# A change to a kernel

A Trainium2 kernel in raw Bass. Each change is traced through the code before it is run; then its result is given, and at the end why.

## The inputs

From the reference program:

~~~python
D_MODEL = 1024
BATCH = 1
SEQ = 128
DEPTH = 2
DEC_BATCH = 1
DEC_SEQ = 512
PAST_LEN = 128
GRID_W = 64
HEAD_DIM = 64
H_A = 4
H_B = 8
H_C = 8
KV_C = 2
NA_KH = 8
NA_KW = 16
ROPE_THETA = 10000.0
N_EXPERTS = 16
N_GROUPS = 4
EXPERTS_PER_GROUP = N_EXPERTS // N_GROUPS
TOP_K = 2
D_EXPERT = 256
Q_BLOCK = 128
N_BRANCH = 3
BRANCH_W = H_B * HEAD_DIM
LN_EPS = 1e-5
RMS_EPS = 1e-6
IN_SPLITS = (2 * H_A * HEAD_DIM, 2 * H_A * HEAD_DIM, H_A * 2 * HEAD_DIM,
             H_B * HEAD_DIM, H_B * HEAD_DIM, H_B * HEAD_DIM,
             H_C * HEAD_DIM, KV_C * HEAD_DIM, KV_C * HEAD_DIM)
V_PIECES = (2, 5, 8)
kernel_name = 'hybrid_diffusion_parallel_mixer_step'
~~~

The reference program's inputs, by name, type and shape:

~~~text
x_prompt: float32 [1, 128, 1024]
x_sample: float32 [1, 512, 1024]
c: float32 [1, 1024]
cache_a_k: float32 [1, 2, 128, 2, 4, 64]
cache_a_v: float32 [1, 2, 128, 4, 128]
cache_b_k: float32 [1, 2, 128, 8, 64]
cache_b_v: float32 [1, 2, 128, 8, 64]
cache_c_k: float32 [1, 2, 128, 2, 64]
cache_c_v: float32 [1, 2, 128, 2, 64]
c_ctx: float32 [1024]
w_mod: float32 [2, 1024, 6144]
b_mod: float32 [2, 6144]
w_in: float32 [2, 1024, 3840]
w_gate: float32 [2, 1024, 3072]
b_gate: float32 [2, 3072]
lam: float32 [2, 4, 64]
a_subln: float32 [2, 128]
rpb: float32 [2, 8, 15, 31]
c_qnorm: float32 [2, 64]
c_knorm: float32 [2, 64]
w_br: float32 [2, 3, 512, 1024]
w_o: float32 [2, 1024, 1024]
ln_g: float32 [2, 2, 1024]
ln_b: float32 [2, 2, 1024]
w_router: float32 [1024, 16]
router_bias: float32 [16]
moe_w1: float32 [2, 16, 1024, 256]
moe_w3: float32 [2, 16, 1024, 256]
moe_w2: float32 [2, 16, 256, 1024]
~~~

## The kernel

This version passes the check below. Parts that the changes do not touch are left out, as marked.

~~~python
import math
import numpy as np
import concourse.bass as bass
from concourse import mybir
from contextlib import ExitStack
D = 1024
KB = D // 128
DEPTH = 2
LAT = 4
NT = LAT + 1
CTX = LAT
TOK = NT * 128
LTOK = LAT * 128
HD = 64
NE = 16
DE = 256
GRID_W, ROWS, NA_KW = 64, 8, 16
GW = GRID_W // LAT
LN_EPS, RMS_EPS = 1e-5, 1e-6
ALPHA = (2.0 * DEPTH) ** 0.25
SLOTS = 6
ITEMS = 17
SLOT_COUNT = ITEMS + 1
TAIL_FILL = (0, 0, 8)
FILL = (
    ((4, 6, 0),) + 16 * ((0, 4, 3),) + ((0, 6, 0),),
    ((4, 6, 0),) + 16 * ((0, 4, 3),) + ((0, 6, 0),),
    ((0, 4, 0),) + 8 * ((0, 3, 4), (0, 3, 3)) + ((0, 4, 0),),
)
PIECE = 2048
FAR = -1e30
MOD_FIRST, MOD_LATER = (0, 1, 2, 3), (4, 5, 6, 7, 8, 9, 10, 11)
CHUNKS = {0: (0, 1, 2), 1: (3, 4, 5), 2: (6, 7)}
CHUNK_TYPE = ("q", "k", "v", "q", "k", "v", "q", "kv")
def piece_order():
    order = []
    for br in range(3):
        for c in CHUNKS[br]:
            order += [("mod", MOD_LATER[c], 0), ("mod", MOD_LATER[c], 1)]
            order += [("in", c, 0)] + [("in", c, 1)] * (c < 7)
        order += [("gate", br, q) for q in range(4)]
        order += [("br", br, mg) for mg in range(2)]
    order += [("o", n, h) for n in range(2) for h in range(2)]
    for e in range(NE):
        order += [("w1", e), ("w3", e), ("w2", e)]
    return order
BLOCKS = TOK // 128
EXTRA = (2 * TOK - 1) // 128
MOD_PIECES = [("mod", cg, hf) for cg in MOD_FIRST for hf in range(2)]
PIECES = piece_order()
WALL = MOD_PIECES + PIECES
NM, NP = len(MOD_PIECES), len(PIECES)
AHEAD = 2
POOL_GATES, POOL_OFFSETS = 2, NT - 2
OPEN_AT = NT + 2 - len(MOD_FIRST)
PIECES += [("w1", NE), ("w3", NE), ("w2", NE)]
NB = NE + 1
MOE0 = WALL.index(("w1", 0))
def loads_by(i):
    return i // SLOTS + (i % SLOTS >= AHEAD)
def key_tiles(br, r):
    return list(range(max(r - 1, 0), min(r + 2, LAT))) if br == 1 else list(range(LAT))
def values_at(br, r):
    tiles = key_tiles(br, r)
    return [5] + tiles if br == 1 and r % 2 == 1 else tiles + [5]
def lat(i):
    return divmod(i - 1, 4)
def chunks(br, i):
    if i == 0:
        return 1 if br == 0 else 2
    return (1, 2, 3)[br]
def unit_done(i):
    return i // 4 if i % 4 == 0 else None
def build_kernel(nc, A, OUT):
    f32, bf16, u32, i32 = mybir.dt.float32, mybir.dt.bfloat16, mybir.dt.uint32, mybir.dt.int32
    ALU, ACT, AX = mybir.AluOpType, mybir.ActivationFunctionType, mybir.AxisListType
    ctx = ExitStack()
    def sb(name, shape):
        return ctx.enter_context(nc.sbuf_tensor(name, shape, f32))
    sems = []
    def sem(name):
        s = ctx.enter_context(nc.semaphore(name))
        sems.append(s)
        return s
    with ctx:
        ring = sb("ring", [128, SLOTS, PIECE])
        hT = sb("hT", [128, KB, TOK])
        zT = sb("zT", [128, KB, TOK])
        ident = sb("ident", [128, 128])
        sel = sb("sel", [128, 2])
        cosT = sb("cosT", [128, LAT, HD])
        sinT = sb("sinT", [128, LAT, HD])
        mask = sb("mask", [128, LAT, 3 * GW])
        cs = sb("cs", [128, KB, 32])
        half = sb("half", [128, 16])
        wr = sb("wr", [128, KB, NE])
        rbias = sb("rbias", [128, NE])
        eidx = sb("eidx", [128, NE])
        par = sb("par", [128, 48 + 24 + 128 + 64 + 64 + 256 + 2])
        bmod, bgate = par[:, 0:48], par[:, 48:72]
        subln, qnw, knw = par[:, 72:200], par[:, 200:264], par[:, 264:328]
        lam, laminit = par[:, 328:584], par[:, 584:586]
        nlam = sb("nlam", [128, 1])
        modcol = sb("modcol", [128, 48, 2])
        gsm = sb("gsm", [128, 2, 512])
        lt = ctx.enter_context(nc.sbuf_tensor("lt", [128, 128], bf16))
        ones = ctx.enter_context(nc.sbuf_tensor("ones", [128, 128], bf16))
        tokid = ctx.enter_context(nc.sbuf_tensor("tokid", [128, NT, 2], bf16))
        selbf = ctx.enter_context(nc.sbuf_tensor("selbf", [128, NT, NE], bf16))
        iota1 = sb("iota1", [128, 128])
        ebase = sb("ebase", [128, 2, NE])
        idx = ctx.enter_context(nc.sbuf_tensor("idx", [128, NE + 1], u32))
        yrow = ctx.enter_context(nc.sbuf_tensor("yrow", [128, 2, NT], u32))
        ovi = ctx.enter_context(nc.sbuf_tensor("ovi", [128, EXTRA + 1], i32))
        small_i = sb("small_i", [128, 2])
        nmax = sb("nmax", [128, 16])
        rsum = sb("rsum", [128, 16])
        rinv = sb("rinv", [128, 32])
        cmax, csum, cinv = sb("cmax", [128, 8]), sb("csum", [128, 8]), sb("cinv", [128, 8])
        cratio = sb("cratio", [128, 4])
        ratio = sb("ratio", [128, 2])
        small = sb("small", [128, 64])
        R = sb("R", [128, 26112])
        def area(start, size):
            return R[:, start:start + size]
        QT = area(0, 2560).rearrange("p (b t) -> p b t", b=4)
        KT = area(2560, 3072).rearrange("p (s t) -> p s t", s=4)
        V = area(5632, 3072).rearrange("p (t e) -> p t e", t=6)
        P = area(8704, 2560).rearrange("p (s a k) -> p s a k", s=2, a=2)
        oT = area(11264, 2560).rearrange("p (b t) -> p b t", b=4)
        PT = area(13824, 1280).rearrange("p (a k) -> p a k", a=2)
        modraw = area(14336, 512)
        MB = area(15104, 3072).rearrange("p (s k) -> p s k", s=2)
        WB = area(18176, 768).rearrange("p (s r u) -> p s r u", s=2, r=ROWS)
        SG = area(18944, 5120).rearrange("p (m t) -> p m t", m=KB)
        tok = area(24064, 1024).rearrange("p (s k) -> p s k", s=2)
        tmpA, tmpB = area(25088, 512), area(25600, 512)
        x = area(0, 5120).rearrange("p (t n) -> p t n", t=NT)
        rows = area(5120, 6144).rearrange("p (a n) -> p a n", a=6)
        rowsB = area(18944, 2048).rearrange("p (a n) -> p a n", a=2)
        SH = area(15872, 2048).rearrange("p (v n) -> p v n", v=2)
        SC = area(24064, 2048).rearrange("p (v n) -> p v n", v=2)
        G1 = area(13824, 2048).rearrange("p (v n) -> p v n", v=2)
# ... lines 144 to 149 left out
        ovq = area(12960, 6 * 64).rearrange("p (a c) -> p a c", a=6)
        ovt = area(13824, 2 * EXTRA * 64).rearrange("p (a j c) -> p a j c", a=2, j=EXTRA)
        G2 = area(15872, 2048).rearrange("p (v n) -> p v n", v=2)
        zf = zT[:].rearrange("p k t -> p (k t)")
        xg = zf[:, 0:3072].rearrange("p (s n) -> p s n", s=3)
        xgT = zf[:, 3072:5120].rearrange("p (s k t) -> p s k t", s=2, k=KB)
        ysb = area(18944, 2048).rearrange("p (s n) -> p s n", s=2)
        he = area(23040, 512).rearrange("p (s m t) -> p s m t", s=2, m=2)
        sig = area(23552, 256).rearrange("p (m t) -> p m t", m=2)
        hot = area(23808, 640).bitcast(bf16).rearrange("p (s t n) -> p s t n", s=2, t=NT)
        Y1 = zf.rearrange("p (t n) -> p t n", t=NT)
        Y2 = area(20480, 5120).rearrange("p (t n) -> p t n", t=NT)
        ps = ctx.enter_context(nc.psum_tensor("ps", [128, 8, 512], f32))
        def flat(bank, n):
            return ps[:, bank:bank + 2, :].rearrange("p b n -> p (b n)")[:, 0:n]
        sg = [zT[:], SG, SG]
        score_all = ps[:, 0:4, :].rearrange("p b n -> p (b n)")
        pair_score = score_all[:, 0:1792].rearrange("p (a n) -> p a n", a=2)[:, :, 0:640]
        bank_score = score_all.rearrange("p (a n) -> p a n", a=2)[:, :, 0:512]
        y_init = ctx.enter_context(nc.semaphore("output_rows_filled"))
        full = [sem(f"piece_loaded_{s}") for s in range(SLOTS)]
        freed = sem("pieces_used")
        consts_in, cs_in, sel_in = sem("constants_loaded"), sem("conditions_loaded"), sem("selector_loaded")
        par_in = sem("layer_parameters_loaded")
        cache_k_in, cache_v_in = sem("cache_k_loaded"), sem("cache_v_loaded")
        bias_in = sem("bias_loaded")
        x_in, rows_in = sem("x_loaded"), sem("rows_loaded")
        x_out, new_k_out, new_v_out = sem("x_stored"), sem("new_k_stored"), sem("new_v_stored")
        pe_mod, pe_ext = sem("mod_rows_summed"), sem("mod_columns_summed")
        pe_xT, pe_acc, pe_tp = sem("x_transposed"), sem("projected"), sem("qk_transposed")
        pe_first = sem("first_keys_scored")
        pe_score, pe_pt, pe_pv = sem("scores_ready"), sem("probs_transposed"), sem("values_mixed")
        pe_at = sem("diff_out_transposed")
        pe_gate, pe_br, pe_y = sem("gate_ready"), sem("branch_ready"), sem("y_ready")
        pe_rt, pe_h, pe_e = sem("router_ready"), sem("hidden_ready"), sem("expert_ready")
        v_chain = sem("dve_chain")
        a_mod, a_hT, a_copy, a_qk = sem("mod_rows_kept"), sem("hT_ready"), sem("unit_copied"), sem("qk_kept")
        a_exp, a_pt, a_oT, a_sg = sem("exp_ready"), sem("probsT_kept"), sem("diff_oT_kept"), sem("sigmoid_ready")
        a_rt, a_esg = sem("router_sigmoid"), sem("expert_sigmoid")
        a_gs, mrow_out = sem("mod_rows_summed_kept"), sem("mod_rows_stored")
        g_in, g2_in = sem("modulation_rows_loaded"), sem("second_gate_loaded")
        h_out, y_out = [sem("expert_inputs_stored_0"), sem("expert_inputs_stored_1")], [sem("expert_outputs_stored_0"), sem("expert_outputs_stored_1")]
        xg_in = [sem(f"tokens_gathered_{s}") for s in range(3)]
        yt_in = [sem(f"outputs_gathered_{t}") for t in range(NT)]
        a_xg, a_y, a_ln = sem("expert_input_kept"), sem("expert_output_kept"), sem("x_scaled")
        a_w, pe_rank, pe_idx, pe_xg = sem("first_output_weighed"), sem("ranks_counted"), sem("slots_filled"), sem("tokens_transposed")
        v_h2, v_rt, v_hot, v_idx, v_nmr = sem("h2_ready"), sem("chosen_ready"), sem("slot_onehot_ready"), sem("slot_tokens_ready"), sem("mean_ready")
        v_yrow, v_ov = sem("output_rows_ready"), sem("extra_blocks_ready")
        v_mod, v_unit, v_bias, v_max = sem("mod_columns_ready"), sem("unit_normed"), sem("scores_moved"), sem("max_ready")
        v_rinv, v_prow, v_oev, v_anorm = sem("rinv_ready"), sem("probs_normed"), sem("o_kept"), sem("diff_out_normed")
        v_sq, v_z, v_G, v_ln = sem("squares_summed"), sem("z_ready"), sem("gate_rows_kept"), sem("x_normed")
        v_lnv, v_he = sem("variance_ready"), sem("expert_hidden_kept")
        v_sum, g_gated = sem("outputs_summed"), sem("outputs_gated")
        v_gain, g_x = sem("gain_applied"), sem("offset_added")
        v_lam, v_x = sem("lambda_dots"), sem("x_final")
        a_lam = sem("lambda_exps")
        g_rs, g_mb, g_zero = sem("rstd_ready"), sem("bias_masked"), sem("kT_zeroed")
        all_sems = range(sems[0].num, sems[-1].num + 1)
        class Chain:
            def __init__(self, eng):
                self.eng, self.n = eng, {}
            def step(self, ins, s, wait=True):
                ins.then_inc(s, 1)
                self.n[s.num] = self.n.get(s.num, 0) + 1
                if wait:
                    self.eng.wait_ge(s, self.n[s.num])
            def count(self, s):
                return self.n.get(s.num, 0)
        PU = [(br, c, t) for br in range(3) for c in CHUNKS[br] for t in range(NT)]
        QU = [i for i, (br, c, t) in enumerate(PU) if CHUNK_TYPE[c] != "v"]
        def by_dve(c, t):
            return c in (6, 7) or (c in (0, 1) and t < LAT)
        DU = [i for i, (br, c, t) in enumerate(PU) if by_dve(c, t)]
        AU = [i for i, (br, c, t) in enumerate(PU) if not by_dve(c, t) or c == 7]
        NEW_K = [i for i, (br, c, t) in enumerate(PU) if t == CTX and CHUNK_TYPE[c] in ("k", "kv")]
        def item(br, i):
            return ITEMS * br + i
        def max_done(br, i):
            return item(br, i) + 1
        def exps_done(br, i):
            return item(br, i) + 1
        def moved(br, i):
            return {0: 1, 1: 2 + i, 2: ITEMS + 2}[br]
        PTC = []
        for br in range(3):
            for s in range(1, SLOT_COUNT + 2):
                if s <= ITEMS:
                    PTC += [(br, "probs", s - 1, c) for c in range(chunks(br, s - 1))]
                if br == 0 and s >= 3 and unit_done(s - 3) is not None:
                    PTC.append((br, "out", unit_done(s - 3), 0))
        ptc_at = {k: n for n, k in enumerate(PTC)}
        def chunk_banks(c):
            br, kind, i, n = c
            if kind == "probs" and br == 0 and i:
                return (3, 4)
            return (3 + (n == 1),)
        def same_bank_before(n):
            own = chunk_banks(PTC[n])
            return max((j for j in range(n) if set(own) & set(chunk_banks(PTC[j]))), default=None)
        def probs_kept(br, i):
            return probs_ready(br, i, chunks(br, i) - 1)
        def probs_ready(br, i, c):
            return len([k for k in PTC[:ptc_at[(br, "probs", i, c)] + 1] if k[1] == "probs"])
        def unit_no(br, u):
            return 5 * br + u
        def width(br, r):
            return 128 * (len(key_tiles(br, r)) + 1)
        def fills(br):
            n = [TAIL_FILL[br] * 2]
            for before, between, after in FILL[br]:
                n += [before, between, after]
            assert sum(n) == 16 * KB, (br, sum(n))
            return n
        def halves(br, s, at):
            n = fills(br)
            j = 0 if s is None else 1 + 3 * s + at
            done = sum(n[:j])
            return range(done // KB, (done + n[j]) // KB)
        MB_AT = [0, 384, 768, 1280]
        MB_ZERO = (256, 1152)
        MB_ROW = [0, 256, 768, 1152]
        def further_ranks(ch, j):
            emask, rk = route[:, 12, 0, :], route[:, 13, :, 0]
            col = slice(j, j + 1) if isinstance(j, int) else j
            ch.step(nc.vector.tensor_scalar(emask, ebase[:, 1, :], 3.0, None, ALU.mult), v_chain)
            ch.step(nc.vector.tensor_scalar(emask, emask, ovf[:, 0, col], None, ALU.is_equal), v_chain)
            ch.step(nc.vector.tensor_tensor(route[:, 14], route[:, 9], emask.unsqueeze(1).to_broadcast([128, NT, NE]), ALU.mult), v_chain)
            ch.step(nc.vector.reduce_sum(rk.unsqueeze(2), route[:, 14], axis=AX.X), v_chain)
            ch.step(nc.vector.tensor_scalar(rk, rk, ovf[:, 1, col], None, ALU.subtract), v_chain)
        def norm_stats(ch, t):
            st = lnst[:, 16 * (t % 2):16 * (t % 2) + 16]
            o = 4 * (t % 2)
            for n in range(2):
                ch.step(nc.vector.bn_stats(st[:, 6 * n:6 * n + 6], x[:, t, 512 * n:512 * n + 512]), v_chain)
            ch.step(nc.vector.bn_aggr(st[:, 12:14], st[:, 0:12]), v_chain)
            ch.step(nc.vector.tensor_scalar(small[:, 34 + o:35 + o], st[:, 13:14], LN_EPS, None, ALU.add), v_lnv)
        def norm_shift(dve, ch, t, n_pow):
            st = lnst[:, 16 * (t % 2):16 * (t % 2) + 16]
            o = 4 * (t % 2)
            dve.wait_ge(g_rs, n_pow + t + 1)
            ch.step(nc.vector.tensor_scalar(st[:, 14:15], st[:, 12:13], small[:, 32 + o:33 + o], -1.0, ALU.mult, ALU.mult), v_nmr)
        def norm_gain(ch, t, k):
            ch.step(nc.vector.tensor_tensor(x[:, t, :], x[:, t, :], rows[:, 2 + k, :], ALU.mult), v_chain)
            ch.step(nc.vector.tensor_tensor(x[:, t, :], x[:, t, :], rows[:, 4 + k, :], ALU.add), v_x)
        def scale_tile(act, ch, t, n):
            act.wait_ge(v_nmr, n)
            ch.step(nc.scalar.activation(x[:, t, :], x[:, t, :], ACT.Identity, scale=small[:, 32 + 4 * (t % 2):33 + 4 * (t % 2)],
                                         bias=lnst[:, 16 * (t % 2) + 14:16 * (t % 2) + 15]), a_ln)
        def scale_power(pool, ch, n, t):
            pool.wait_ge(v_lnv, n)
            o = 4 * (t % 2)
            ch.step(nc.gpsimd.tensor_tensor(small[:, 32 + o:33 + o], small[:, 34 + o:35 + o], half[:, 0:1], ALU.pow), g_rs)
        def open_sp(sp, lay):
            for i in range(NM):
                if i >= SLOTS:
                    sp.wait_ge(freed, i - SLOTS + 1)
                sp.dma_start(ring[:, i % SLOTS, :], A["wall"][lay, i]).then_inc(full[i % SLOTS], 16)
            last_in = {j: max(i for i in range(NM) if i % SLOTS == j) for j in range(AHEAD)}
            for j in sorted(last_in, key=last_in.get):
                sp.wait_ge(freed, last_in[j] + 1)
                sp.dma_start(ring[:, j, :], A["wall"][lay, NM + j]).then_inc(full[j], 16)
            for s in range(SLOTS):
                sp.wait_ge(full[s], 16 * (len(range(s, NM, SLOTS)) + (s < AHEAD)))
        def open_pe(pe):
            for i, cg in enumerate(MOD_FIRST):
                if i:
                    pe.wait_ge(a_mod, i)
                for hf in range(2):
                    n = 2 * i + hf
                    pe.wait_ge(full[n % SLOTS], 16 * (n // SLOTS + 1))
                    w = ring[:, n % SLOTS, :].rearrange("p (k n) -> p k n", k=4)
                    for j in range(4):
                        last = nc.tensor.matmul(ps[32 * j:32 * j + 32, 6, :], cs[:, 4 * hf + j, :], w[:, j, :], start=hf == 0, stop=hf == 1)
                last.then_inc(pe_mod, 1)
                pe.wait_ge(a_mod, i + 1)
                if i:
                    pe.wait_ge(v_mod, i)
                for b in range(4):
                    last = nc.tensor.matmul(ps[:, 7, 2 * b:2 * b + 2], modraw[:, 128 * b:128 * b + 128], sel[:, 0:2], start=True, stop=True)
                    if b in (1, 2):
                        last.then_inc(freed, 1)
                last.then_inc(pe_ext, 1)
        def open_act(act, ch, i):
            act.wait_ge(pe_mod, i + 1)
            ch.step(nc.scalar.copy(modraw[:], ps[:, 6, :]), a_mod)
        def open_dve(dve, ch, i):
            cg = MOD_FIRST[i]
            if i == 0:
                dve.wait_ge(par_in, 16)
            dve.wait_ge(pe_ext, i + 1)
            dst = modcol[:, 4 * cg:4 * cg + 4, :]
            b = bmod[:, 4 * cg:4 * cg + 4].unsqueeze(2).to_broadcast([128, 4, 2])
            scale = cg in (2, 3)
            ch.step(nc.vector.tensor_tensor(dst, ps[:, 7, 0:8].rearrange("p (b v) -> p b v", v=2), b, ALU.add), v_chain if scale else v_mod)
            if scale:
                ch.step(nc.vector.tensor_scalar(dst, dst, 1.0, None, ALU.add), v_mod)
        with nc.Block() as block:
            names = [("ident", ident), ("cosT", cosT), ("sinT", sinT),
                     ("mask", mask), ("wr", wr), ("rbias", rbias), ("eidx", eidx), ("iota1", iota1), ("ebase", ebase)]
            @block.sync
            def _(sp):
                sp.dma_start(cs[:], A["cs"]).then_inc(cs_in, 16)
                sp.dma_start(sel[:], A["sel"]).then_inc(sel_in, 16)
                sp.dma_start(par[:], A["par"][0]).then_inc(par_in, 16)
                open_sp(sp, 0)
            @block.gpsimd
            def _(pool):
                nc.gpsimd.memset(half[:], -0.5).then_inc(g_rs, 1)
            @block.tensor
            def _(pe):
                pe.wait_ge(sel_in, 16)
                pe.wait_ge(v_z, 1)
                open_pe(pe)
            @block.scalar
            def _(act):
                ch = Chain(act)
                act.wait_ge(cs_in, 16)
                nc.scalar.activation(hT[:, :, 0:32], cs[:], ACT.Sigmoid).then_inc(a_sg, 1)
                act.dma_start(zf[:, 0:256 + 2 * NT], A["counting"]).then_inc(rows_in, 16)
                act.dma_start(x[:], A["x"].rearrange("t p n -> p t n")).then_inc(x_in, 16)
                for n, t in names:
                    act.dma_start(t[:], A[n]).then_inc(consts_in, 16)
                for i in range(len(MOD_FIRST)):
                    open_act(act, ch, i)
                act.wait_ge(x_in, 16)
                act.wait_ge(consts_in, 16 * len(names))
                for s in range(SLOTS):
                    act.wait_ge(full[s], 16 * (len(range(s, NM, SLOTS)) + (s < AHEAD)))
                for lo in range(NE + 1, NE + EXTRA, 4):
                    n = min(4, NE + EXTRA - lo)
                    act.dma_start(A["y_rows"][lo:lo + n], A["x"][0:n]).then_inc(y_init, 16)
            @block.vector
            def _(dve):
# ... lines 383 to 393 left out
        with nc.Fori(0, DEPTH) as layer:
            with nc.Block() as block:
# ... lines 396 to 420 left out
                    def powers(dst, src):
                        ch.step(nc.gpsimd.tensor_tensor(dst, src, half[:, 0:dst.shape[1]], ALU.pow), g_rs)
                    def load_bias(b):
                        pool.dma_start(WB[:], A["bias"][layer, 2 * b:2 * b + 2].rearrange("s p r u -> p s r u")).then_inc(bias_in, 16)
# ... lines 425 to 486 left out
                    def spread(dst, q, s):
                        for v in range(2):
                            pool.dma_start(dst[:, v, :], A["mrows"][v, q].partition_broadcast(128)).then_inc(s, 16)
# ... lines 490 to 496 left out
                    def gather(e, s):
                        pool.indirect_dma_start(out=xg[:, s, :], out_offset=None, in_=A["h_rows"],
                                                in_offset=bass.IndirectOffsetOnAxis(ap=idx[:, e:e + 1], axis=0)).then_inc(xg_in[s], 16)
# ... lines 500 to 519 left out
                def _(pe):
                    piece, owed, waited = [0], [0], set()
                    def take(kind, j=0):
                        i = piece[0] + j
                        assert PIECES[i][0] == kind, (PIECES[i], kind)
                        if i not in waited and i >= AHEAD:
                            waited.add(i)
                            pe.wait_ge(full[i % SLOTS], 16 * loads_by(i))
                        return ring[:, i % SLOTS, :]
                    def used(n):
                        owed[0] += n
                        piece[0] += n
                    def mm(out, w, m, start, stop, frees=True, **kw):
                        ins = nc.tensor.matmul(out, w, m, start=start, stop=stop, **kw)
                        if frees and owed[0]:
                            owed[0] -= 1
                            ins.then_inc(freed, 1)
                        return ins
# ... lines 538 to 551 left out
                    def mod_rows(cg):
                        pe.wait_ge(a_mod, n_cg[0])
                        if n_cg[0] > 1:
                            pe.wait_ge(a_gs, n_cg[0] - 1)
                        mm(ps[0:2, 7, :], sel[:, 0:2], modraw[:], True, True, frees=False).then_inc(pe_ext, 1)
                    def transpose_x(first):
                        for k in range(KB):
                            if k >= 2:
                                pe.wait_ge(a_hT, 2 * (first + k - 1))
                            for t in range(NT):
                                last = nc.tensor.transpose(ps[:, 2 * (k % 2) + (t == CTX), 128 * (t % LAT):128 * (t % LAT) + 128],
                                                           x[:, t, 128 * k:128 * k + 128], ident[:])
                            last.then_inc(pe_xT, 1)
# ... lines 565 to 578 left out
                    def project(br):
# ... lines 580 to 603 left out
                        if br == 2:
                            for q in (len(QU) - 2, len(QU) - 1):
                                fill(br, TAIL_FILL[br])
                                transpose_unit(q)
                    filled, n_first = [0], [0]
# ... lines 609 to 626 left out
                    def key_slot(br, b):
                        return b if br < 2 else b // 2
                    def score_tile(br, b, a, r, out, k0, n):
                        lo = 64 * a
                        return nc.tensor.matmul(out, QT[lo:lo + 64, b, 128 * r:128 * r + 128], KT[lo:lo + 64, key_slot(br, b), k0:k0 + n],
                                                start=True, stop=True)
                    def scores(br, i):
# ... lines 634 to 649 left out
                        if br == 1:
                            tiles = key_tiles(br, r)
                            n = 128 * len(tiles)
                            at, c = (128, 0) if r % 2 else (0, n)
                            for a in range(2):
                                score_tile(br, b, a, r, ps[:, 2 * a, at:at + n], 128 * tiles[0], n)
                            for a in range(2):
                                last = score_tile(br, b, a, r, ps[:, 2 * a, c:c + 128], 640, 128)
# ... lines 658 to 666 left out
                    def chunk_free(br, kind, i, c):
                        j = same_bank_before(ptc_at[(br, kind, i, c)])
                        if j is not None and PTC[j][0] == br:
                            if PTC[j][1] == "out":
                                pe.wait_ge(a_oT, PTC[j][2] + 1)
                            else:
                                pe.wait_ge(a_pt, probs_ready(br, PTC[j][2], PTC[j][3]))
# ... lines 674 to 716 left out
                    def transpose_out(u):
                        pe.wait_ge(v_anorm, u + 1)
                        chunk_free(0, "out", u, 0)
                        for r in range(4):
                            last = nc.tensor.transpose(ps[:, 3, 128 * r:128 * r + 128], tok[:, u % 2, 128 * r:128 * r + 128], ident[:])
                        last.then_inc(pe_at, 1)
                    def attend(br):
                        for s in range(SLOT_COUNT):
# ... lines 725 to 737 left out
                            else:
                                fill(br, after)
                            if br == 0 and s >= 3 and unit_done(s - 3) is not None:
                                transpose_out(unit_done(s - 3))
                    def branch_out(br, m, ks):
                        b = 6 * (m % 2)
                        w = take("br").rearrange("p (k n) -> p k n", k=4)
                        for k in ks:
                            wk = w[:, k, 128 * (m % 4):128 * (m % 4) + 128]
                            mm(ps[:, b, :], wk, oT[:, k, 0:512], k == 0, k == 3)
                            last = mm(ps[:, b + 1, 0:128], wk, oT[:, k, 512:640], k == 0, k == 3, frees=False)
                        return last
# ... lines 750 to 771 left out
                    def transpose_h2(t):
                        pe.wait_ge(v_h2, t + 1)
                        if t:
                            pe.wait_ge(a_hT, 2 * KB + t)
                        for k in range(KB):
                            last = nc.tensor.transpose(ps[:, 6 + k // 4, 128 * (k % 4):128 * (k % 4) + 128],
                                                       h2[:, t % 2, 128 * k:128 * k + 128], ident[:])
                        last.then_inc(pe_xT, 1)
                    pe.wait_ge(v_z, 3 * KB)
                    def router(t):
                        pe.wait_ge(a_hT, 2 * KB + t + 1)
                        for k in range(KB):
                            last = mm(ps[:, 5, NE * t:NE * t + NE], hT[:, k, 128 * t:128 * t + 128], wr[:, k, :], k == 0, k == KB - 1,
                                      frees=k < KB - 1)
                        last.then_inc(pe_rt, 1)
# ... lines 787 to 807 left out
                    def fill_slots(e):
                        pe.wait_ge(v_hot, e + 1)
                        if e:
                            pe.wait_ge(v_idx, e)
                        for t in range(NT):
                            last = nc.tensor.matmul(ps[:, 6, 0:2], hot[:, e % 2, t, :], tokid[:, t, :], start=t == 0, stop=t == NT - 1)
                        last.then_inc(pe_idx, 1)
                    def transpose_tokens(e):
                        pe.wait_ge(xg_in[e % 3], 16 * (e // 3 + 1))
                        if e:
                            pe.wait_ge(a_xg, e)
                        for k in range(KB):
                            last = nc.tensor.transpose(ps[:, 2 + k // 4, 128 * (k % 4):128 * (k % 4) + 128],
                                                       xg[:, e % 3, 128 * k:128 * k + 128], ident[:])
                        last.then_inc(pe_xg, 1)
                    def hidden(e, j, w):
                        w = w.rearrange("p (k n) -> p k n", k=8)
                        for m in range(2):
                            for k in range(KB):
                                last = mm(ps[:, e % 2, 128 * (2 * j + m):128 * (2 * j + m) + 128], w[:, k, 128 * m:128 * m + 128],
                                          xgT[:, e % 2, k, :], k == 0, k == KB - 1, frees=k < KB - 1)
                        return last
                    def expert_out(e, w):
                        pe.wait_ge(v_he, e + 1)
                        if e:
                            pe.wait_ge(a_y, e)
                        w = w.rearrange("p (m n) -> p m n", m=2)
                        for n in range(2):
                            for m in range(2):
                                last = mm(ps[:, 4 + n, :], he[:, e % 2, m, :], w[:, m, 512 * n:512 * n + 512], m == 0, m == 1, frees=False)
                        last.then_inc(pe_e, 1)
                    for e in range(3):
                        fill_slots(e)
                    transpose_tokens(0)
                    for e in range(NB):
                        pe.wait_ge(a_xg, e + 1)
                        if e >= 2:
                            pe.wait_ge(v_he, e - 1)
                        hidden(e, 0, take("w1", int(e > 0)))
                        if e + 1 < NB:
                            transpose_tokens(e + 1)
                        if e:
                            expert_out(e - 1, take("w2"))
                            used(2)
                            hidden(e, 1, take("w3")).then_inc(pe_h, 1)
                            used(1)
                        else:
                            hidden(e, 1, take("w3", 1)).then_inc(pe_h, 1)
                            used(2)
                        if e + 3 < NB:
                            fill_slots(e + 3)
                    expert_out(NB - 1, take("w2"))
                    used(1)
                    assert piece[0] == len(PIECES)
                @block.scalar
                def _(act):
                    ch = Chain(act)
                    act.wait_ge(v_lam, 2)
                    ch.step(nc.scalar.activation(small[:, 2:4], small[:, 0:2], ACT.Exp), a_lam)
                    n_cg = [0]
                    def keep_mod(cg):
                        act.wait_ge(pe_mod, n_cg[0] + 1)
                        ch.step(nc.scalar.copy(modraw[:], ps[:, 6, :]), a_mod)
                        n_cg[0] += 1
                    def store_mod(cg):
                        k = MOD_LATER.index(cg)
                        act.wait_ge(pe_ext, k + 1)
                        if k >= 2:
                            act.wait_ge(mrow_out, 16 * (k - 1))
                        ch.step(nc.scalar.copy(gsm[0:2, k % 2, :], ps[0:2, 7, :]), a_gs)
                        if k:
                            act.wait_ge(mrow_out, 16 * k)
                        act.dma_start(A["mrows"][:, k // 2, 512 * (k % 2):512 * (k % 2) + 512], gsm[0:2, k % 2, :]).then_inc(mrow_out, 16)
                    def modulate(first, sc, sh):
                        for k in range(KB):
                            act.wait_ge(pe_xT, first + k + 1)
                            b = 2 * (k % 2)
                            for v, (dst, src) in enumerate(((hT[:, k, 0:512], ps[:, b, :]), (hT[:, k, 512:640], ps[:, b + 1, 0:128]))):
                                ch.step(nc.scalar.activation(dst, src, ACT.Identity, scale=modcol[:, sc + k, v:v + 1],
                                                             bias=modcol[:, sh + k, v:v + 1]), a_hT)
                    modulate(0, 8, 0)
                    act.wait_ge(x_out, 16)
                    act.wait_ge(pe_xT, KB)
                    def tok_free(q):
                        if q >= 2:
                            act.wait_ge(pe_tp, q - 1)
                            n = len([i for i in NEW_K if i in QU and QU.index(i) <= q - 2])
                            if n:
                                act.wait_ge(new_k_out, 16 * n)
                    def keep_unit(q):
                        br, c, t = PU[QU[q]]
                        act.wait_ge(pe_tp, q + 1)
                        nb = 2 if c == 7 else 4
                        src = ps[:, 4 + q % 2, 0:128 * nb].rearrange("p (b t) -> p b t", b=nb)
                        if CHUNK_TYPE[c] == "q":
                            ch.step(nc.scalar.activation(QT[:, :, 128 * t:128 * t + 128], src, ACT.Copy, scale=HD ** -0.5), a_qk)
                        else:
                            ch.step(nc.scalar.copy(KT[:, 0:nb, 128 * t:128 * t + 128], src), a_qk)
                    def project(br):
                        for c in CHUNKS[br]:
                            keep_mod(MOD_LATER[c])
                            for t in range(NT):
                                i = PU.index((br, c, t))
                                if i in AU:
                                    act.wait_ge(pe_acc, i + 1)
                                    if CHUNK_TYPE[c] in ("v", "kv"):
                                        if t == CTX and br:
                                            act.wait_ge(new_v_out, 16 * br)
                                        dst, src = (V[:, t, :], ps[:, i % 4, :]) if c < 7 else (V[:, t, 0:128], ps[:, i % 4, 128:256])
                                    else:
                                        q = QU.index(i)
                                        tok_free(q)
                                        dst, src = tok[:, q % 2, :], ps[:, i % 4, :]
                                    ch.step(nc.scalar.copy(dst, src), a_copy)
                                if t == 0:
                                    store_mod(MOD_LATER[c])
                                if i and i - 1 in QU and PU[i - 1][0] == br and i + 1 < len(PU):
                                    keep_unit(QU.index(i - 1))
                        if br == 2:
                            gates(br, range(1))
                            keep_unit(len(QU) - 2)
                            gates(br, range(1, 2))
                            keep_unit(len(QU) - 1)
                    def gates(br, hs):
                        for h in hs:
                            m, part = divmod(h, 2)
                            if br == 0 and h == 0:
                                act.wait_ge(v_lam, 3)
                            if br == 2 and h == 0:
                                act.wait_ge(v_z, 2 * KB)
                            act.wait_ge(pe_gate, 16 * br + h + 1)
                            ch.step(nc.scalar.activation(sg[br][:, m, 320 * part:320 * part + 320], ps[:, 6 + part, 0:320], ACT.Tanh,
                                                         scale=0.5, bias=bgate[:, 8 * br + m:8 * br + m + 1]), a_sg)
                    def exps(br, i):
                        act.wait_ge(v_max, max_done(br, i))
                        if i == 0:
                            ch.step(nc.scalar.activation(P[:, 0, :, 0:512], P[:, 0, :, 0:512], ACT.Exp), a_exp)
                            return
                        if i >= 2:
                            act.wait_ge(pe_pt, probs_ready(br, i - 2, chunks(br, i - 2) - 1))
                        n = 2 * (i % 8)
                        w = width(br, lat(i)[1])
                        for a in range(2):
                            dst = P[:, i % 2, a, 0:w]
                            src = dst if br == 1 else pair_score[:, a, :]
                            ins = nc.scalar.activation(dst, src, ACT.Exp, bias=nmax[:, n + a:n + a + 1], accum_out=rsum[:, n + a:n + a + 1])
                        ch.step(ins, a_exp)
                    def keep_probs(br, i):
                        for c in range(chunks(br, i)):
                            act.wait_ge(pe_pt, probs_ready(br, i, c))
                            if c == 0 and i:
                                act.wait_ge(pe_pv, item(br, i))
                            if i and br == 0:
                                dst, src = PT[:, 0, :], flat(3, 640)
                            elif i and br == 2 and c == 2:
                                dst, src = PT[:, :, 512:640], ps[:, 3, 0:256].rearrange("p (a k) -> p a k", a=2)
                            else:
                                w = 512 if i == 0 or br == 2 else width(br, lat(i)[1])
                                dst, src = PT[:, c, 0:w], ps[:, 3 + c, 0:w]
                            ch.step(nc.scalar.copy(dst, src), a_pt)
                    def keep_out(u):
                        act.wait_ge(pe_at, u + 1)
                        src = ps[:, 3, :]
                        dst = oT[:, :, 512:640] if u == 0 else oT[:, u - 1, 0:512]
                        ch.step(nc.scalar.copy(dst, src.rearrange("p (b t) -> p b t", b=4) if u == 0 else src), a_oT)
                    def attend(br):
                        for s in range(SLOT_COUNT):
                            if s:
                                gates(br, halves(br, s, 0))
                            if s < ITEMS:
                                exps(br, s)
                            if s:
                                keep_probs(br, s - 1)
                            gates(br, [h for at in range(3) for h in halves(br, s, at) if s == 0 or at])
                            if br == 0 and s >= 3 and unit_done(s - 3) is not None:
                                keep_out(unit_done(s - 3))
                        if br == 0:
                            keep_out(4)
                    for br in range(3):
                        project(br)
                        attend(br)
                    def keep_h2(t):
                        act.wait_ge(v_h2, t + 1)
                        act.dma_start(A["h_rows"][128 * t:128 * t + 128, :], h2[:, t % 2, :]).then_inc(h_out[t % 2], 16)
                        act.wait_ge(pe_xT, KB + t + 1)
                        ch.step(nc.scalar.copy(hT[:, :, 128 * t:128 * t + 128], flat(6, 1024).rearrange("p (k t) -> p k t", k=KB)), a_hT)
                    for t in range(NT):
                        if t:
                            keep_h2(t - 1)
                        scale_tile(act, ch, t, t + 1)
                    keep_h2(NT - 1)
                    act.wait_ge(pe_rt, NT)
                    ch.step(nc.scalar.activation(route[:, 0].rearrange("p t e -> p (t e)"), ps[:, 5, 0:NT * NE], ACT.Sigmoid), a_rt)
                    def keep_tokens(e):
                        act.wait_ge(pe_xg, e + 1)
                        if e >= 2:
                            act.wait_ge(pe_h, e - 1)
                        ch.step(nc.scalar.copy(xgT[:, e % 2].rearrange("p k t -> p (k t)"), flat(2, 1024)), a_xg)
                    def keep_output(e):
                        act.wait_ge(pe_e, e + 1)
                        if e >= 2:
                            act.wait_ge(y_out[e % 2], 16 * (e // 2))
                        ch.step(nc.scalar.copy(ysb[:, e % 2, :], flat(4, 1024)), a_y)
                        act.dma_start(A["y_rows"][e], ysb[:, e % 2, :]).then_inc(y_out[e % 2], 16)
                    keep_tokens(0)
                    for e in range(NB):
                        if e + 1 < NB:
                            keep_tokens(e + 1)
                        if e:
                            keep_output(e - 1)
                        act.wait_ge(pe_h, e + 1)
                        if e:
                            act.wait_ge(v_he, e)
                        ch.step(nc.scalar.activation(sig.rearrange("p m t -> p (m t)"), ps[:, e % 2, 0:256], ACT.Sigmoid), a_esg)
                    keep_output(NB - 1)
                    for s in range(2):
                        act.wait_ge(y_out[s], 16 * len(range(s, NB, 2)))
                @block.vector
                def _(dve):
                    ch = Chain(dve)
                    V_ = nc.vector
                    lv = lam.rearrange("p (a b n) -> p a b n", a=2, b=2)
                    lp = tmpA[:, 0:128].rearrange("p (a n) -> p a n", a=2)
                    ch.step(V_.tensor_tensor(lp, lv[:, :, 0], lv[:, :, 1], ALU.mult), v_lam)
                    ch.step(V_.reduce_sum(small[:, 0:2], lp, axis=AX.X), v_lam)
                    dve.wait_ge(a_lam, 1)
                    ch.step(V_.tensor_tensor(nlam[:], small[:, 3:4], small[:, 2:3], ALU.subtract), v_chain)
                    ch.step(V_.tensor_tensor(nlam[:], nlam[:], laminit[:, 0:1], ALU.subtract), v_chain)
                    ch.step(V_.tensor_scalar(subln, subln, laminit[:, 1:2], None, ALU.mult), v_chain)
                    ch.step(V_.tensor_scalar(bgate, bgate, 0.5, None, ALU.mult), v_lam)
                    def rope(dst, src, t, nh, s):
                        c = cosT[:, t, :].unsqueeze(1).to_broadcast([128, nh, HD])
                        sn = sinT[:, t, :].rearrange("p (i b) -> p i b", b=2)
                        sp2 = src.rearrange("p h (i b) -> p h i b", b=2)
                        tb = tmpB[:, 0:HD * nh].rearrange("p (h i b) -> p h i b", h=nh, b=2)
                        ch.step(V_.tensor_tensor(dst, src, c, ALU.mult), v_chain)
                        for a in range(2):
                            sa = sn[:, :, a].unsqueeze(1).to_broadcast([128, nh, HD // 2])
                            ch.step(V_.tensor_tensor(tb[:, :, :, a], sp2[:, :, :, 1 - a], sa, ALU.mult), v_chain)
                        ch.step(V_.tensor_tensor(dst, dst, tb.rearrange("p h i b -> p h (i b)"), ALU.add), s)
                    def mean_squares(n, w):
                        ch.step(V_.tensor_tensor(tmpB[:, 0:n * w], tmpA[:, 0:n * w], tmpA[:, 0:n * w], ALU.mult), v_chain)
                        ch.step(V_.reduce_sum(small[:, 0:n], tmpB[:, 0:n * w].rearrange("p (h d) -> p h d", h=n), axis=AX.X), v_chain)
                        ch.step(V_.tensor_scalar(small[:, 0:n], small[:, 0:n], 1.0 / w, RMS_EPS, ALU.mult, ALU.add), v_sq)
                    def rms_scaled(n, w):
                        dve.wait_ge(g_rs, ch.count(v_sq))
                        a = tmpA[:, 0:n * w].rearrange("p (h d) -> p h d", h=n)
                        ch.step(V_.tensor_tensor(a, a, small[:, 8:8 + n].unsqueeze(2).to_broadcast([128, n, w]), ALU.mult), v_chain)
                        return a
# ... lines 1057 to 1087 left out
                    def project(br):
                        for c in CHUNKS[br]:
                            for t in range(NT):
                                i = PU.index((br, c, t))
                                if i in DU:
                                    unit(i)
# ... lines 1094 to 1169 left out
                    def norm_output(u):
                        a = rms_scaled(4, 128)
                        if u == 0:
                            dve.wait_ge(new_k_out, 16)
                        if u >= 2:
                            dve.wait_ge(pe_at, u - 1)
                        ch.step(V_.tensor_tensor(tok[:, u % 2, :].rearrange("p (h d) -> p h d", h=4), a,
                                                 subln.unsqueeze(1).to_broadcast([128, 4, 128]), ALU.mult), v_anorm)
                    def attend(br):
                        for s in range(ITEMS + 2):
                            done = unit_done(s - 2) if s >= 2 else None
                            if s < ITEMS:
                                maxima(br, s)
                            if done is not None:
                                output(br, done)
                            if s < ITEMS:
                                finish(br, s)
                            if done is not None and br == 0:
                                norm_output(done)
                    for br in range(3):
                        project(br)
# ... lines 1191 to 1229 left out
                    def plane(k):
                        return route[:, k]
                    def tiny(k):
                        return route[:, 18 + k // 4, :, 4 * (k % 4):4 * (k % 4) + 4]
                    def op2(dst, a, b, op):
                        ch.step(V_.tensor_tensor(dst, a, b, op), v_chain)
                    def wide(a, n):
                        return a.to_broadcast([128, NT, n])
# ... lines 1238 to 1241 left out
                    T = [tiny(k) for k in range(8)]
# ... lines 1243 to 1251 left out
                    def first_best(dst, v, idx, n, tmp, top):
                        ch.step(V_.reduce_max(top, v, axis=AX.X), v_chain)
                        op2(tmp, v, wide(top, n), ALU.is_equal)
                        op2(tmp, tmp, idx.unsqueeze(1).to_broadcast([128, NT, n]), ALU.mult)
                        ch.step(V_.reduce_max(top, tmp, axis=AX.X), v_chain)
                        op2(dst, tmp, wide(top, n), ALU.is_equal)
# ... lines 1258 to 1277 left out
                    def slot_onehot(e):
                        if e >= 2:
                            dve.wait_ge(pe_idx, e - 1)
                        if e == NE:
                            further_ranks(ch, 0)
                            ch.step(V_.tensor_tensor(hot[:, e % 2], route[:, 13, :, 0:1].to_broadcast([128, NT, 128]),
                                                     iota1[:].unsqueeze(1).to_broadcast([128, NT, 128]), ALU.is_equal), v_hot)
                            return
                        ch.step(V_.tensor_tensor(hot[:, e % 2], rk1[:, :, e:e + 1].to_broadcast([128, NT, 128]),
                                                 iota1[:].unsqueeze(1).to_broadcast([128, NT, 128]), ALU.is_equal), v_hot)
                    def slot_tokens(e):
                        dve.wait_ge(pe_idx, e + 1)
                        ch.step(V_.reduce_sum(small_i[:, 0:1], ps[:, 6, 0:2], axis=AX.X), v_chain)
                        ch.step(V_.tensor_copy(idx[:, e:e + 1], small_i[:, 0:1]), v_idx)
# ... lines 1292 to 1366 left out
                        def _(sp):
                            first = sp.value_load(ovi[0:1, bass.ds(j, 1)], min_val=0, max_val=3 * (NE - 1))
                            for s in range(3):
                                sp.dma_start(ring[:, s, :], A["wall"][layer, first + (MOE0 + s)]).then_inc(full[s], 16)
                            for s in range(3):
                                sp.wait_ge(full[s], 16)
                        @block.gpsimd
                        def _(pool):
                            pool.wait_ge(v_idx, 1)
                            pool.indirect_dma_start(out=xg[:, 0, :], out_offset=None, in_=A["h_rows"],
                                                    in_offset=bass.IndirectOffsetOnAxis(ap=idx[:, NE:NE + 1], axis=0)).then_inc(xg_in[0], 16)
                            pool.wait_ge(xg_in[0], 16)
                            pool.dma_reset(all_sems)
# ... lines 1380 to 1434 left out
                def _(sp):
                    sp.dma_start(par[:], A["par"][following]).then_inc(par_in, 16)
                    sp.wait_ge(yt_in[NT // 2], 32)
                    open_sp(sp, following)
                @block.tensor
                def _(pe):
                    open_pe(pe)
# ... lines 1442 to 1461 left out
                def _(act):
                    ch = Chain(act)
                    for s in range(NT + 2):
                        if s < NT:
                            act.wait_ge(yt_in[s], 32)
                            ch.step(nc.scalar.activation(Y1[:, s, :], Y1[:, s, :], ACT.Copy, scale=wts[:, 0, s:s + 1]), a_w)
                        if s >= 2:
                            scale_tile(act, ch, s - 2, s - 1)
                        if s >= OPEN_AT:
                            open_act(act, ch, s - OPEN_AT)
# ... lines 1472 to 1499 left out
            def _(sp):
                sp.dma_start(OUT["y"].rearrange("t p n -> p t n"), x[:]).then_inc(x_out, 16)
                sp.wait_ge(x_out, 16)
def positions():
    g, r, c = np.meshgrid(np.arange(LAT), np.arange(ROWS), np.arange(GW), indexing="ij")
    return (r * GRID_W + g * GW + c).ravel()
def rope_tables():
    t = positions()
    n = HD // 4
    freqs = (np.float32(10000.0) ** (-np.arange(n, dtype=np.float32) / np.float32(n))).astype(np.float32)
    ang = np.concatenate([(t // GRID_W).astype(np.float32)[:, None] * freqs,
                          (t % GRID_W).astype(np.float32)[:, None] * freqs], -1)
    cos, sin = np.cos(ang), np.sin(ang)
    c = np.stack([cos, cos], -1).reshape(LAT, 128, HD)
    s = np.stack([-sin, sin], -1).reshape(LAT, 128, HD)
    return (np.ascontiguousarray(a.transpose(1, 0, 2).astype(np.float32)) for a in (c, s))
def window_mask():
    m = np.full((128, LAT, 3 * GW), FAR, np.float32)
    for g in range(LAT):
        for ci in range(GW):
            c = g * GW + ci
            cs = min(max(c - NA_KW // 2, 0), GRID_W - NA_KW)
            for u in range(3 * GW):
                k = GW * (g - 1) + u
                if cs <= k < cs + NA_KW:
                    m[ci::GW, g, u] = 0
    return m
def lay_out(i):
    f = np.float32
    L = DEPTH
# ... lines 1530 to 1555 left out
    def kparts(w, n0, n1):
        w = w[:, n0:n1]
        return w.reshape(-1, 128, n1 - n0).transpose(1, 0, 2).reshape(128, -1)
# ... lines 1559 to 1629 left out
def kernel(**inputs):
# ... lines 1631 to 1635 left out
    A = {k[3:]: nc.dram_tensor(k, v.shape, f32, kind="ExternalInput").ap() for k, v in arrays.items()}
    A["x_state"] = nc.dram_tensor("x_state", (NT, 128, D), f32, kind="Internal").ap()
    A["h_rows"] = nc.dram_tensor("h_rows", (TOK, D), f32, kind="Internal").ap()
    A["y_rows"] = nc.dram_tensor("y_rows", (NE + EXTRA, 128, D), f32, kind="Internal").ap()
    A["mrows"] = nc.dram_tensor("mrows", (2, 4, D), f32, kind="Internal").ap()
    shapes = {"y": (NT, 128, D), "ak": (DEPTH, 128, 512), "av": (DEPTH, 128, 512), "bk": (DEPTH, 128, 512),
              "bv": (DEPTH, 128, 512), "ck": (DEPTH, 128, 128), "cv": (DEPTH, 128, 128)}
    OUT = {k: nc.dram_tensor("out_" + k, s, f32, kind="ExternalOutput").ap() for k, s in shapes.items()}
# ... lines 1644 to 1653 left out
~~~

## The check

Each version is built for the chip and then run in the instruction-level simulator with its race detector on. The run must end, and the outputs must be finite and agree with the reference within bounds. A version can fail by a data race, a semaphore race, a deadlock, NaN or inf, wrong values, a read of memory that it has not written, or a refusal by the build. The simulator fills memory that was never written with NaN and refuses most reads of bytes that still belong to an earlier tile.

## Change 1, to the kernel above

~~~diff
--- before.py
+++ after.py
@@ -21,11 +21,11 @@
 SLOTS = 6
 ITEMS = 17
 SLOT_COUNT = ITEMS + 1
-TAIL_FILL = (0, 0, 8)
+TAIL_FILL = (0, 0, 0)
 FILL = (
-    ((4, 6, 0),) + 16 * ((0, 4, 3),) + ((0, 6, 0),),
-    ((4, 6, 0),) + 16 * ((0, 4, 3),) + ((0, 6, 0),),
-    ((0, 4, 0),) + 8 * ((0, 3, 4), (0, 3, 3)) + ((0, 4, 0),),
+    17 * ((0, 0, 0),) + ((128, 0, 0),),
+    17 * ((0, 0, 0),) + ((128, 0, 0),),
+    17 * ((0, 0, 0),) + ((128, 0, 0),),
 )
 PIECE = 2048
 FAR = -1e30
@@ -262,9 +262,8 @@
             return n
         def halves(br, s, at):
             n = fills(br)
-            j = 0 if s is None else 1 + 3 * s + at
-            done = sum(n[:j])
-            return range(done // KB, (done + n[j]) // KB)
+            done = sum(n[:1 + 3 * s + at])
+            return range(done // KB, (done + n[1 + 3 * s + at]) // KB)
         MB_AT = [0, 384, 768, 1280]
         MB_ZERO = (256, 1152)
         MB_ROW = [0, 256, 768, 1152]
@@ -924,9 +923,10 @@
                                 if i and i - 1 in QU and PU[i - 1][0] == br and i + 1 < len(PU):
                                     keep_unit(QU.index(i - 1))
                         if br == 2:
-                            gates(br, range(1))
+                            done = TAIL_FILL[br] // KB
+                            gates(br, range(done))
                             keep_unit(len(QU) - 2)
-                            gates(br, range(1, 2))
+                            gates(br, range(done, 2 * done))
                             keep_unit(len(QU) - 1)
                     def gates(br, hs):
                         for h in hs:
~~~

### Trace

1. The diff, hunk by hunk.
 - `TAIL_FILL` becomes `(0, 0, 0)`. `FILL` becomes seventeen empty slots and `(128, 0, 0)` at slot 17, per branch. It touches the PE gate matmuls (banks 6 and 7, gate pieces of `ring`, `freed`, `pe_gate`) and the ACT gates (`a_sg`, `zT` or `SG`).
 - `halves` loses the `s is None` arm.
 - ACT `project` for branch 2 replaces the constants 1 and 2 with `done` and `2 * done`, where `done = TAIL_FILL[br] // KB`.

2. Counts. `fills(br)` has 1 + 3·18 = 55 entries. Entry 0 is 0, and entry 1 + 3·17 + 0 = 52 is 128. The sum is 128 = 16·8, so `assert sum(n) == 16 * KB` holds. Each `FILL[br]` has 18 entries, matching `SLOT_COUNT`. `halves(br, 0, at)`: all ranges are `range(0, 0)`. `halves(br, 8, 0)` has `done` = 0 and n = 0, so it is empty. `halves(br, 17, 0)` gives `range(0, 16)`. `halves(br, 17, 1)` has `done` = 128 and gives `range(16, 16)`, empty. Every half 0..15 is therefore issued once per branch on ACT.

3. Branch 2 in `project`. `done` = 0, so both `gates` calls are over empty ranges, and `keep_unit(len(QU) - 2)` and `keep_unit(len(QU) - 1)` follow directly. On PE, `fill(br, TAIL_FILL[br])` is `fill(2, 0)` before each `transpose_unit(q)`. Neither engine has tail gates left. The body of `fill` is partly left out; zero-length calls already existed (`before` = 0 in slots 1 to 17).
 Is a wait lost with these gates? `gates` carries `act.wait_ge(v_z, 2 * KB)` for branch 2, half 0. That wait protects `SG`, which branch 1's merge reads. It moves with half 0 to slot 17, still before the first write of `SG` in branch 2. `v_lam` ≥ 3 likewise stays in front of branch 0's first use of `bgate`.

4. Order of PE and ACT in slot 17. ACT: `if s: gates(br, halves(br, s, 0))`, then no `exps` since 17 is not below `ITEMS`, then `keep_probs(br, 16)`. The PE order inside `attend` is partly left out; the name `before` and the ACT order put this fill ahead of the slot's transposes.
 Could the two wait on each other? Half h needs `pe_gate` ≥ 16·br + h + 1. Halves alternate `ps[:, 6 + part, 0:320]`, so PE can run two halves ahead and then needs `a_sg`. ACT runs all sixteen in sequence without needing any other PE result: h = 0 needs `pe_gate` 1, h = 7 needs 8, h = 15 needs 16 in branch 0. Before slot 17 ACT ends with `keep_probs(br, 15)`, whose `pe_pv` wait is `item(br, 15)`, that is values through item 14. That belongs to earlier PE work than a fill at slot 17. If PE instead transposed item 16 before the fill, a bank wait on ACT's later copy (`chunk_free`) could turn that into a cycle, so this rests on the fill coming first. No cycle appears there.

5. PE output transposes. In branch 0, `transpose_out` runs at s = 3, 7, 11, 15 with matching `keep_out` on ACT. `keep_out(4)` follows the loop. None lies in slot 17, so the sixteen gates do not split a pair.

6. Ring pieces. `used` raises `owed`, and only `mm` pays it with `freed`. `score_tile` and the printed transposes use `nc.tensor` directly. Does the missing gate work in slots 0 to 16 starve a load? After `project`, the last "in" piece or pieces may stay owed until the first gate matmul, now in slot 17. The first gate piece i sits in the slot that held i − 6. Between them lie five pieces (for branch 0: in, in, mod, mod, in), so piece i − 6 had its release paid by later `mm` calls. `take("gate")` can therefore be met without the owed increments. Once its matmuls run, each pays one debt, and the following gate and "br" pieces load in order. The piece order itself, in then gate then br, is unchanged.
 One exposure remains: if SP queued something attention needs, such as a cache load, behind a piece load waiting for those owed increments, attention could not reach slot 17. SP's main stream is left out, so this stays unestablished.

7. Banks 6 and 7. Are there other users between the old and the new place? Scores use banks 0 to 2 (views of `score_all`), probability and output transposes 3 and 4 (`chunk_banks`), units 4 and 5. `mod` rows use 6 and 7, during `project` only, and `branch_out` uses 6 and 7 for odd m after the gates. The old schedule ran gates through every slot, so another use of these two banks in attention is unlikely. Moving gates later only lengthens the distance from the `mod` readers. At the end, the old last halves were copied by ACT after `keep_probs(br, 16)`; the new ones are copied before it, so any ordering carried by `a_pt` to `branch_out` now covers the gate reads too. The Trainium skill's PSUM page says that engines must be kept apart by bank and quadrant; on the printed accesses that ordering gets stronger.

8. Lifetime of the gate buffers. Branch 0 writes `zT`, branches 1 and 2 write `SG` at R[18944:24064]. `WB` ends at 18944 and `tok` starts at 24064, so no attention buffer is overlapped. The gate input `hT` is next rewritten by `keep_h2`, after all branches. `merge` is partly left out; the sixteen `a_sg` steps per branch still happen in the same order with the same counts.

9. The `halves` arm. A caller passing `None` would raise at `3 * s`. The printed callers in ACT's `attend` pass integers, and `project` uses ranges. This closes on printed lines.

10. Weighing. The change concentrates gates in one slot on both engines through the same tables, loses no wait, and keeps counts of 16 per branch. The riskiest access is branch 2's late write to `SG`, closed by `act.wait_ge(v_z, 2 * KB)`. The residual risk is a deadlock through owed `freed` increments on SP's unseen stream. The forecast is a pass, with slower execution.

Verdict before the run: it passes the check (chance of passing: 86 in 100).

### Result

The version passed the check. It also gave the right result on a Trainium2 chip.

## Why change 1 passed

A near version deadlocked:

~~~text
DeadlockException: Deadlock detected!
simulate(): machine quiescent with 11 timeline(s) still parked — deadlock:
  Core 0: PE waits for ACT, ACT waits for PE.
  The program has branches, so an instruction said to be still to come may never run.
  Core 0: PE is stuck at I-2722 (EventSemaphore, just before kernel.py:631): qk_kept (Sem140) is 28 and must be >= 30. ACT I-4750 (Activation, kernel.py:903) adds 1 on each pass of its loop, and ACT is stuck in that loop at I-5462; 29 more instructions would add to it.
[cut]
~~~

From that version to this one:

~~~diff
--- before.py
+++ after.py
@@ -263,7 +263,6 @@
         def halves(br, s, at):
             n = fills(br)
-            j = 0 if s is None else 1 + 3 * s + at
-            done = sum(n[:j])
-            return range(done // KB, (done + n[j]) // KB)
+            done = sum(n[:1 + 3 * s + at])
+            return range(done // KB, (done + n[1 + 3 * s + at]) // KB)
         MB_AT = [0, 384, 768, 1280]
         MB_ZERO = (256, 1152)
@@ -925,7 +924,8 @@
                                     keep_unit(QU.index(i - 1))
                         if br == 2:
-                            gates(br, range(1))
+                            done = TAIL_FILL[br] // KB
+                            gates(br, range(done))
                             keep_unit(len(QU) - 2)
-                            gates(br, range(1, 2))
+                            gates(br, range(done, 2 * done))
                             keep_unit(len(QU) - 1)
                     def gates(br, hs):
~~~

The place that could most easily have broken is the end of branch 2's `project` on ACT. PE now does no gate work there: `TAIL_FILL` is `(0, 0, 0)`, so `fill(br, TAIL_FILL[br])` before each of the last two `transpose_unit(q)` calls has zero length. ACT must then expect no gates there either. `done = TAIL_FILL[br] // KB` gives 0, so `gates(br, range(done))` and `gates(br, range(done, 2 * done))` are empty. ACT reaches both `keep_unit` calls, and all sixteen halves follow in slot 17.

The near version kept `gates(br, range(1))` in front of `keep_unit(len(QU) - 2)`. Half 0 of branch 2 waits for `pe_gate` ≥ 16·2 + 0 + 1 = 33, while two finished branches supply 32. `QU` holds 6 chunks × 5 tiles = 30 units. With the last two not kept, `qk_kept` stands at 28, and PE must see 30 before it goes on, so it never reaches slot 17. That is the reported cycle. The message does not name ACT's semaphore at I-5462; `pe_gate` is likely.

The rule comes from the code, confirmed by the message: both in-order streams must agree on their gate counts, so that ACT does not wait for a gate that PE issues only after a signal ACT has still to give. The `halves` hunk changes no printed caller's result.

The trace in hindsight. The forecast was right. Step 3 decided it: "Neither engine has tail gates left." Step 6 is false in "for branch 0: in, in, mod, mod, in": the five pieces between the first gate piece and the one six before it are in, mod, mod, in, in. The count of five stands. Step 10 put the greatest risk on `SG` and `v_z`; the near run shows it was the tail gates, which step 3 had closed without naming the cycle.

Steps 4, 6 and 7 rested partly on left-out lines of `fill`, `attend` and SP's stream, and step 3's remark on merge did too. The pass, with the right result on the chip, settles step 6's doubt about owed `freed` increments and step 4's about slot 17.

To carry over. When a change moves work between slots of a schedule that a producer and a consumer engine both follow, check that every hard-coded count on either side follows the same table, above all where a wait for that work stands before a signal the producer needs to continue.
